# A change to a kernel

A Trainium2 kernel in raw Bass. Each change is traced through the code before it is run; then its result is given, and at the end why.

## The inputs

From the reference program:

~~~python
D_MODEL = 1024
BATCH = 1
SEQ = 256
DEPTH = 1
D_MIX = D_MODEL
GLA_HEADS = 4
GLA_DV = (D_MIX // 2) // GLA_HEADS
GLA_DK = GLA_DV // 2
GLA_LOWRANK = 16
GLA_TAU = 16.0
GLA_CHUNK = 16
ATT_HEADS = 8
ATT_HD = (D_MIX - GLA_HEADS * GLA_DV) // ATT_HEADS
DILATIONS = ((128, 1), (512, 4), (2048, 16))
ATT_BLOCK = 128
N_GROUPS = 4
EXPERTS_PER_GROUP = 8
N_EXPERTS = N_GROUPS * EXPERTS_PER_GROUP
TOP_K = 2
D_FF_EXPERT = 512
MOE_BLOCK = 128
EPS = 1e-6
GLA_QK = GLA_HEADS * GLA_DK
GLA_V = GLA_HEADS * GLA_DV
ATT_W = ATT_HEADS * ATT_HD
IN_SIZES = (GLA_QK, GLA_QK, GLA_V, GLA_V, GLA_LOWRANK, ATT_W, ATT_W, ATT_W)
IN_SPLITS = tuple(sum(IN_SIZES[:i + 1]) for i in range(len(IN_SIZES) - 1))
IN_COLS = sum(IN_SIZES)
CTX_LEN = 256
GRID_W = 64
CHUNK = 64
HG_DK = 128
HG_HEADS = D_MODEL // HG_DK
HG_DV = D_MODEL // HG_HEADS
HG_FDIM = HG_HEADS * HG_DK
HG_VDIM = HG_HEADS * HG_DV
ML_HEADS = 4
ML_DV = D_MODEL // ML_HEADS
ML_DK = ML_DV // 2
ML_QKDIM = ML_HEADS * ML_DK
def setup_inputs(seed=0):
    out = dict(first_inputs(seed))
    for name, value in second_inputs(seed + 1).items():
        if name != "x":
            out[name + "_2"] = value
    return out
def setup_inputs(seed=0):
    import zlib
    import numpy as np
    out = dict(_drawn_inputs(seed))
    spreads = {}
    factors = {'router_group_b': 6.566,
     'router_expert_b': 3.429,
     'ctx_2': 2.771,
     'b_ada_2': 2.693,
     'norm1_g_2': 8.0,
     'norm2_g_2': 11.787,
     'hg_lb_logits_2': 6.852,
     'hg_norm_g_2': 8.0,
     'ml_conv_b_2': 64.0,
     'ml_norm_g_2': 44.694,
     'b_group_2': 20.003,
     'b_router_2': 46.504,
     'final_norm_g_2': 7.995,
     'ml_conv_w_2': 6.702}
    for name, (base, spread) in spreads.items():
        noise = np.random.default_rng([zlib.crc32(name.encode()), seed]).standard_normal(out[name].shape)
        drawn = base * np.exp(spread * noise) if base else spread * noise
        out[name] = jnp.asarray(drawn.astype(out[name].dtype))
    for name, factor in factors.items():
        out[name] = (out[name] * factor).astype(out[name].dtype)
    return out
~~~

## The kernel

This version passes the check below. Parts that the changes do not touch are left out, as marked.

~~~python
from contextlib import ExitStack, contextmanager
import concourse.bass as bass
from concourse import mybir
ALU = mybir.AluOpType
ACT = mybir.ActivationFunctionType
AX_X = mybir.AxisListType.X
F32 = mybir.dt.float32
I32 = mybir.dt.int32
U8 = mybir.dt.uint8
P = 128
D = 1024
T = 256
TT = T // P
KD = D // P
# ... lines 15 to 23 left out
NE, NG, EPG = 32, 4, 8
FF = 512
KF = FF // P
SLOTS = 32
MAXBLK = 2 * T // SLOTS + NE
class Chain:
    def __init__(self, sem):
        self.sem, self.n = sem, 0
# ... lines 32 to 38 left out
def phase(nc, tag):
    sems = []
    with ExitStack() as st:
        def sb(name, shape, dt=F32):
            return st.enter_context(nc.sbuf_tensor(tag + name, shape, dt))
        def sem(name):
            sems.append(nc.alloc_semaphore(tag + name))
            return sems[-1]
        yield st, sb, sem
    nc.clear_and_free_semaphores(sems)
    nc.all_engine_barrier()
def setup(nc, stack):
# ... lines 51 to 54 left out
    c.ring = sb("weight_ring", [P, 6, KD * FF])
    c.h = sb("residual", [P, TT, D])
    c.ident = sb("ident", [P, P])
    c.ones = sb("ones", [P, P])
    c.neg_half = sb("neg_half", [P, 16])
# ... lines 60 to 70 left out
    c.ps = stack.enter_context(nc.psum_tensor("ps", [P, 8, BANK], F32))
    c.vch = Chain(stack.enter_context(nc.semaphore("vector_steps")))
# ... lines 73 to 102 left out
def piece(c, slot, n=FF, k=KD):
    return c.ring[:, slot, 0:k * n].rearrange("p (k n) -> p k n", k=k)
def load_one(c, sp, sems, u, which, W, e=None, third=None):
    e = bass.ds(u, 1) if e is None else e
    slot = 3 * u + which
    if which == 2:
        src = W[2][0, e].rearrange("o (p k) f -> p o (k f)", k=KF)
    else:
        src = W[which][0, e].rearrange("o (p k) f -> p o (k f)", k=KD)
    dst = c.ring[:, slot, :] if u < 2 else third[:, which, :]
    sp.dma_start(dst.rearrange("p (o n) -> p o n", o=1), src).then_inc(sems[slot], 16)
def load_cols(c, sp, sems, slot, w, a):
    sp.dma_start(piece(c, slot), w[0, :, a:a + 512].rearrange("(k p) n -> p k n", p=P)).then_inc(sems[slot], 16)
def row_view(ap, a, b, parts=P):
    return ap[0:1, a:b].to_broadcast([parts, b - a])
PT_GROUPS = [(it, jt, half) for it in range(TT) for jt in range(it + 1) for half in range(2)]
def mixer1(c, t, mod):
    nc, ps, h = c.nc, c.ps, c.h
    with phase(nc, "m1_") as (st, sb, sem):
# ... lines 122 to 127 left out
        stat = sb("stat", [P, 2, 16])
# ... lines 129 to 147 left out
        add = sb("add", [P, TT, T])
# ... lines 149 to 173 left out
        s_sq, s_stat, s_rstd, s_n = sem("squares"), sem("stat"), sem("rstd"), sem("normed")
# ... lines 175 to 209 left out
        def _(sp):
# ... lines 211 to 223 left out
            W = [t[x] for x in ("expert_w1", "expert_w3", "expert_w2")]
            for x in read_order[NX - 6:]:
                sp.wait_ge(*read(x))
                load_one(c, sp, c.s_e1, slots[x] // 3, slots[x] % 3, W)
        @block.gpsimd
        def _(pool):
            link = lambda ins: c.pch(pool, ins)
            pool.memset(c.neg_half[:], -0.5).then_inc(s_zero, 1)
# ... lines 232 to 238 left out
            pool.memset(c.ones[:], 1.0).then_inc(s_iota, 1)
            pool.wait_ge(s_stat, 1)
            pool.wait_ge(s_zero, 1)
            pool.tensor_tensor(stat[:, 1, 0:TT], stat[:, 0, 0:TT], c.neg_half[:, 0:TT], ALU.pow).then_inc(s_rstd, 1)
# ... lines 243 to 246 left out
            pool.dma_start(gn[:], row_view(t["gla_norm_g"], 0, GDV)).then_inc(s_gn, 16)
# ... lines 248 to 252 left out
            pool.tensor_tensor(stat[:, 1, 0:8], stat[:, 0, 0:8], c.neg_half[:, 0:8], ALU.pow).then_inc(s_orstd, 1)
        @block.tensor
        def _(pe):
# ... lines 256 to 290 left out
            def scores(it, heads, bank):
                w = (it + 1) * P
                for a in heads:
                    r = slice((a % 2) * 64, (a % 2) * 64 + 64)
# ... lines 295 to 298 left out
            def p_transposes(g):
                it, jt, half = PT_GROUPS[g]
# ... lines 301 to 305 left out
                for q in range(4):
                    last = pe.transpose(ps[:, g % 4, q * P:(q + 1) * P], src[:, half * 4 + q, jt * P:(jt + 1) * P], c.ident[:])
# ... lines 308 to 322 left out
            def level(l):
# ... lines 324 to 330 left out
                for hh in range(2):
                    for tile in range(TT if l < NLV else 1):
                        for par in range(2):
                            r = slice(par * 64, par * 64 + 64)
# ... lines 335 to 344 left out
            def mod_piece(i):
                pe.wait_ge(*has_come(ADA + i))
                if i == 0:
# ... lines 348 to 350 left out
                    pe.matmul(ps[:, 6, 0:4 * KD], brow[:], each[:].rearrange("k q i r -> k (q i r)"), start=True, stop=False, skip_group_check=True)
                w = piece(c, slots[ADA + i])
                for k in range(KD):
                    j = k % 4
                    last = pe.matmul(ps[32 * j:32 * j + 32, 7, :], mcs[:, k, 32 - 2 * i:64 - 2 * i], w[:, k, :],
                                     start=(i == 0 and k < 4), stop=(i == NP_ - 1 and k >= 4), skip_group_check=True)
                last.then_inc(s_mpart, 1)
            def mod_total():
                pe.wait_ge(s_mptk, 1)
                for q in range(4):
                    last = pe.matmul(ps[:, 6, q * KD:(q + 1) * KD], mpart[:, q * P:(q + 1) * P], pick[:, 0:KD],
                                     start=False, stop=(q == 3), skip_group_check=True)
# ... lines 363 to 416 left out
            def merge(tt, half, ks):
                for k in ks:
                    last = pe.matmul(ps[:, 4 + 2 * half + tt, :], nT[:, k, tt * P:(tt + 1) * P], piece(c, slots[WO + half])[:, k, :],
                                     start=(k == 4), stop=(k == 3))
                return last
            for half in range(2):
                pe.wait_ge(*has_come(WO + half))
# ... lines 424 to 434 left out
            for tt in range(TT):
                pe.wait_ge(s_cT, tt + 1)
                for half in range(2):
                    merge(tt, half, range(4)).then_inc(s_mix, 1)
        @block.scalar
        def _(act):
# ... lines 441 to 449 left out
            act.activation(junk, h[:, 1, :], ACT.Square, accum_out=stat[:, 0, 1:2]).then_inc(s_sq, 1)
            act.wait_ge(s_rstd, 1)
            act.activation(n[:, 1, :], h[:, 1, :], ACT.Copy, scale=stat[:, 1, 1:2]).then_inc(s_n, 1)
# ... lines 453 to 499 left out
            for g, (it, jt, half) in enumerate(PT_GROUPS):
                act.wait_ge(s_PT, g + 1)
                hs = slice(half * 4, half * 4 + 4)
# ... lines 503 to 534 left out
        def _(dve):
# ... lines 536 to 540 left out
            dve.tensor_tensor_reduce(sq[:], h[:, 0, :], h[:, 0, :], 1.0, 0.0, ALU.mult, ALU.add, stat[:, 0, 0:1]).then_inc(s_sq, 1)
            dve.wait_ge(s_sq, 2)
            dve.tensor_scalar(stat[:, 0, 0:TT], stat[:, 0, 0:TT], 1.0 / D, EPS, ALU.mult, ALU.add).then_inc(s_stat, 1)
            dve.wait_ge(s_rstd, 1)
            dve.tensor_scalar(n[:, 0, :], h[:, 0, :], stat[:, 1, 0:1], None, ALU.mult).then_inc(s_n, 1)
# ... lines 546 to 582 left out
            def take_s1(half):
                dve.wait_ge(s_S, half + 2)
                for par in range(2):
                    a = 4 * half + par
                    ins = dve.tensor_tensor(S1[:, a:a + 3:2, :], ps[:, (2, 0)[half] + par, :].rearrange("p (q n) -> p q n", q=2),
# ... lines 588 to 613 left out
            for i in range(2):
                link(dve.tensor_tensor_scan(G[:, i, :], c.ones[:, 0:1].to_broadcast([P, T]), zT[:, i, :],
# ... lines 616 to 649 left out
            for i2 in range(TT):
# ... lines 651 to 653 left out
                link(dve.tensor_reduce(stat[:, 0, i2 * 4:i2 * 4 + 4], sq[:, 0:512].rearrange("p (a n) -> p a n", a=4), AX_X, ALU.add))
            dve.tensor_scalar(stat[:, 0, 0:8], stat[:, 0, 0:8], 1.0 / GDV, EPS, ALU.mult, ALU.add).then_inc(s_ostat, 1)
            dve.wait_ge(s_orstd, 1)
            dve.wait_ge(s_gn, 16)
            for i2 in range(TT):
                o = n[:, i2, 0:512].rearrange("p (a n) -> p a n", a=4)
                link(dve.tensor_tensor(o, o, stat[:, 1, i2 * 4:i2 * 4 + 4][:, :, None].to_broadcast([P, 4, P]), ALU.mult))
                link(dve.tensor_tensor(o, o, gn[:, None, :].to_broadcast([P, 4, P]), ALU.mult))
                dve.tensor_tensor(n[:, i2, 0:512], n[:, i2, 0:512], gr[:, i2, :], ALU.mult).then_inc(s_cat, 1)
            for tt in range(TT):
                for half in range(2):
                    dve.wait_ge(s_mix, 2 * tt + half + 1)
                    link(dve.tensor_tensor(h[:, tt, half * 512:half * 512 + 512], h[:, tt, half * 512:half * 512 + 512],
                                           ps[:, 4 + 2 * half + tt, :], ALU.add))
O_HQ, O_HF, O_HV, O_HG = 0, 1024, 3072, 4096
O_MQ, O_MV, O_MI, O_MG, O_P11, O_P12 = 5120, 6144, 7168, 7184, 8208, 9232
def context(c, t, sb, sem, nT, sq, wide):
    ps = c.ps
# ... lines 672 to 697 left out
    half = sb("ctx_w", [P, 2, KD * 256])
# ... lines 699 to 715 left out
    stat = sb("ctx_stat", [P, 2, TT])
# ... lines 717 to 726 left out
    s_sq, s_rs, s_gm, s_xn = sem("ctx_squares"), sem("ctx_rstd"), sem("ctx_gain"), sem("ctx_normed")
# ... lines 728 to 732 left out
    def sp_group(sp, g):
        a = cols[g]
        sp.dma_start(half[:, g % 2, :].rearrange("p (k n) -> p k n", k=KD),
# ... lines 736 to 751 left out
    def pool_start(pool):
        pool.wait_ge(c.s_small, SMALL)
        pool.tensor_scalar(mcol[:, 1, :], c.modc[:, 1, KD:2 * KD], 1.0, None, ALU.add).then_inc(s_gm, 1)
        pool.wait_ge(s_gm, 1)
        pool.tensor_tensor(mcol[:, 0, :], c.gain2[:, 0, :], mcol[:, 1, :], ALU.mult).then_inc(s_gm, 1)
        pool.wait_ge(s_sq, 2)
        pool.tensor_scalar(stat[:, 0, :], stat[:, 0, :], 1.0 / D, EPS, ALU.mult, ALU.add).then_inc(s_rs, 1)
        pool.wait_ge(s_rs, 1)
        pool.tensor_tensor(stat[:, 1, :], stat[:, 0, :], c.neg_half[:, 0:TT], ALU.pow).then_inc(s_rs, 1)
    def act_squares(act):
        act.wait_ge(s_x, 16)
        for tt in range(TT):
            act.activation(wideF, xc[:, tt, :], ACT.Square, accum_out=stat[:, 0, tt:tt + 1]).then_inc(s_sq, 1)
            if tt == 0:
                act.wait_ge(s_sq, 1)
    def act_scale(act):
        act.wait_ge(s_rs, 2)
        for tt in range(TT):
            act.activation(xc[:, tt, :], xc[:, tt, :], ACT.Copy, scale=stat[:, 1, tt:tt + 1]).then_inc(s_xn, 1)
# ... lines 771 to 777 left out
    def act_rows(act):
        act.wait_ge(s_gm, 2)
# ... lines 780 to 849 left out
    def pe_main(pe, i):
# ... lines 851 to 854 left out
        w = half[:, g % 2, :].rearrange("p (k n) -> p k n", k=KD)
# ... lines 856 to 858 left out
        for j in range(2):
# ... lines 860 to 865 left out
            if kind in ("mv", "hv"):
                mm = pe.matmul(o, c.ones[0:1, :], brow[:, g % 2, :], start=False, stop=True)
# ... lines 868 to 922 left out
        link = lambda ins: c.vch(dve, ins)
        link(dve.memset(Vm[:, :, MDV:VW], 1.0))
        dve.memset(Xc, 0.0).then_inc(s_pad, 1)
    def dve_step(dve, i):
        link = lambda ins: c.vch(dve, ins)
# ... lines 928 to 937 left out
        if i == 2:
            dve.wait_ge(s_ln, 1)
            link(dve.tensor_tensor(LF, LF, az, ALU.subtract))
            one = c.ones[0:MH, 0:1].to_broadcast([MH, T])
# ... lines 942 to 973 left out
        if i in at_step and groups[at_step[i]][0] in ("mk", "hf"):
# ... lines 975 to 988 left out
            else:
# ... lines 990 to 993 left out
                for j in range(2):
# ... lines 995 to 997 left out
                    link(dve.tensor_tensor_scan(fs, fs, c.ones[:, 0:1].to_broadcast([P, T]), 1.0, ALU.mult, ALU.mult))
# ... lines 999 to 1007 left out
def moe(c, t, w, last):
    nc, ps, h = c.nc, c.ps, c.h
    with phase(nc, w["tag"]) as (st, sb, sem):
        NR = NG + NE
        STATIC = NE - 2
        SETS = w["sets"]
        TURNS = STATIC // SETS
        mod = w.get("mod")
        gain, shift = c.egain, c.eshift
        if mod is not None:
# ... lines 1018 to 1022 left out
        stat = sb("stat", [P, 2, 4])
# ... lines 1024 to 1026 left out
        rb = sb("rb", [P, NR])
        gl = sb("group_logits", [P, TT, NG])
        el = sb("expert_logits", [P, TT, NE])
        tri = sb("tri", [P, P])
# ... lines 1031 to 1036 left out
        ghot = sb("ghot", [P, TT, NG])
        gtmp = sb("gtmp", [P, TT, NG])
# ... lines 1039 to 1041 left out
        both = sb("both", [P, TT, NE])
# ... lines 1043 to 1048 left out
        nblk = sb("nblk", [P, NE])
        nblk_i = sb("nblk_i", [P, NE], I32)
        cum = sb("cum", [P, NE])
        base = sb("base", [P, NE])
        cmp = sb("cmp", [1, MAXBLK - NE, NE])
        eid = sb("eid", [1, MAXBLK - NE])
        eid_i = sb("eid_i", [1, MAXBLK], I32)
        npair = sb("npair", [1, 1])
        npair_i = sb("npair_i", [1, 1], I32)
        wide = sb("wide", [P, 8, P])
        srow = sb("srow", [P, 2, T])
        wrow = sb("wrow", [P, 2, T])
        sp_ = sb("slot_of_partition", [P, 1])
        Gt = sb("Gt", [P, TT, SLOTS])
        Gtmp = sb("Gtmp", [P, TT, SLOTS])
        GwT = sb("GwT", [P, T])
        Gw2 = sb("Gw2", [P, T])
        xg = sb("xg", [P, KD, SLOTS])
        xT = sb("xT", [P, KD, SLOTS])
        act_g = sb("act_g", [P, P])
        g = sb("g", [P, KF, 32])
        gT = sb("gT", [P, KF, 32])
# ... lines 1071 to 1077 stand in the diff
        s_hot, s_pos, s_slot, s_rows, s_rtk = (sem(x) for x in ("hot", "pos_done", "slots", "rows_done", "rows_taken"))
        parts = sq[:, 0:T]
        s_table, s_pad, s_part, s_ptk = sem("block_table"), sem("router_padded"), sem("logit_parts"), sem("parts_taken")
        sems = w["sems"]
        s_w1, s_w3, s_w2 = (sems[x::3] for x in range(3))
        s_half = [sem(f"second_half_in{j}") for j in range(4)]
        third = sb("third_set", [P, 3, KD * FF]) if SETS == 3 else None
        s_up, s_gather, s_comb, s_xm, s_down = (sem(x) for x in (
            "up_done", "gather_done", "combine_done", "x_scaled", "down_done"))
        s_silu, s_xg, s_y = sem("silu_done"), sem("x_transposed"), sem("y_taken")
        s_g, s_gT, s_Gt, s_xT, s_Gw = (sem(x) for x in ("g_ready", "gT_ready", "Gt_ready", "xT_ready", "Gw_ready"))
        s_vo = sem("vector_order")
        s_sum, s_end = sem("end_squares"), sem("end_rows")
        s_out = sem("out_done")
        VO = 5 if x is None else 6
        W = [t[w[x]] for x in ("w1", "w3", "w2")]
        acc = lambda tt, a, b: ps[:, a:b, tt * 256:(tt + 1) * 256]
        def count(eng):
            eng.wait_ge(s_table, 1)
            return eng.value_load(npair_i[0:1, 0:1], min_val=1, max_val=(MAXBLK - STATIC) // 2)
        block = st.enter_context(nc.Block())
        @block.sync
# ... lines 1100 to 1117 stand in the diff
                    sp.dma_start(gate_m[32 * m:32 * m + 32, :], row_view(mod, at, at + 256, 32)).then_inc(s_gm, 16)
            for which in w["late"]:
                load_one(c, sp, sems, 1, which, W)
# ... lines 1121 to 1128 stand in the diff
                sp.wait_ge(s_up, done)
                for half in range(2):
                    cs = slice(half * KD * FF // 2, (half + 1) * KD * FF // 2)
                    for which in range(2):
                        sp.dma_start(c.ring[:, 3 * u + which, cs].rearrange("p (o n) -> p o n", o=1),
                                     W[which][0, e].rearrange("o (p k) f -> p o (k f)", k=KD)[:, :, cs]).then_inc((sems[3 * u + which], s_half[2 * u + which])[half], 16)
                sp.wait_ge(s_down, done)
                load_one(c, sp, sems, u, 2, W, e)
            pairs = count(sp)
            er = sp.alloc_register(w["tag"] + "expert")
            def expert_of(i):
                sp.load(er, eid_i[0:1, bass.ds(i, 1)])
                return bass.ds(sp.snap(er), 1)
            with sp.Fori(0, pairs) as q:
                for u in range(2):
                    load_last(u, expert_of(2 * q + (STATIC + u)), 2 * q + (STATIC + u - 1))
            if last:
                o = t["out"].rearrange("b (t p) d -> p (b t) d", p=P)
                for tt in range(TT):
                    sp.wait_ge(s_end, tt + 1)
                    sp.dma_start(o[:, tt, :], n[:, tt, :]).then_inc(s_out, 16)
                sp.wait_ge(s_out, 16 * TT)
            else:
                sp.wait_ge(s_up, 2 * pairs + STATIC)
                for p in (0, 1, 3):
                    m2_load(c, sp, t, p)
                sp.wait_ge(s_down, 2 * pairs + STATIC)
                m2_load(c, sp, t, 2)
        @block.gpsimd
        def _(pool):
# ... lines 1159 to 1172 stand in the diff
            pool.tensor_tensor(stat[:, 1, 0:TT], stat[:, 0, 0:TT], c.neg_half[:, 0:TT], ALU.pow).then_inc(s_rstd, 1)
        @block.tensor
        def _(pe):
            pe.wait_ge(s_n, 2)
            for b in range(4):
                for q in range(4):
# ... lines 1179 to 1185 stand in the diff
                    pe.wait_ge((s_nTa, s_nTd)[(k // 2) % 2], k // 4 + 1)
                j = k % 2
                mm = pe.matmul(ps[RW * j:RW * j + RW, 4, 0:T], rw[:, k, :], nT[:, k, :], start=(k < 2), stop=(k >= KD - 2))
            mm.then_inc(s_part, 1)
            pe.wait_ge(s_g, 1)
            for tt in range(TT):
                mm = pe.matmul(ps[:, 5, tt * RW:(tt + 1) * RW], parts[:, tt * P:(tt + 1) * P], halves, start=True, stop=True)
            mm.then_inc(s_lg, 1)
            def residual():
                for m in range(4):
                    mm = pe.matmul(ps[:, m, :].rearrange("p (t n) -> p t n", t=TT), c.ident[:], h[:, :, m * 256:(m + 1) * 256],
                              start=True, stop=False, skip_group_check=True)
                mm.then_inc(s_comb, 1)
            if x is not None:
# ... lines 1200 to 1210 stand in the diff
                        mm = pe.matmul(ps[32 * j:32 * j + 32, 5, 0:256], Gt[:, tt, :], n[:, tt, j * 256:(j + 1) * 256],
                                       start=(tt == 0), stop=(tt == TT - 1))
                mm.then_inc(s_gather, 1)
            def combine():
                for tt in range(TT):
                    for m in range(4):
                        r = slice(32 * m, 32 * m + 32)
                        mm = pe.matmul(ps[:, m, tt * 256:(tt + 1) * 256], GwT[r, tt * P:(tt + 1) * P], y[r, :],
                                       start=False, stop=False, skip_group_check=True)
                mm.then_inc(s_comb, 1)
            pe.wait_ge(s_Gt, 1)
            gather()
            def expert(i, q, u):
                here = c.ring[:, 3 * u:3 * u + 3, :] if u < 2 else third[:]
                w13 = here[:, 0:2, :].rearrange("p w (k f) -> p w k f", k=KD)
                w2 = here[:, 2, :].rearrange("p (k f) -> p k f", k=KF)
                known = isinstance(i, int)
                pe.wait_ge(s_xT, i + 1)
                pe.wait_ge(s_g, i + 1)
                for k in range(KD):
# ... lines 1231 to 1236 stand in the diff
                            pe.wait_ge(s_w3[u], 16 * q + (16 * TURNS + 16))
                        else:
                            pe.wait_ge(s_half[2 * u], 16 * q + 16)
                            pe.wait_ge(s_half[2 * u + 1], 16 * q + 16)
                    for j in range(4):
# ... lines 1242 to 1247 stand in the diff
                    if x is not None:
                        x.pe_taken(pe)
                    residual()
                elif x is not None and known:
                    x.pe_early(pe, i)
                pe.wait_ge(s_Gt, i + 2)
                pe.wait_ge(s_y, i + 1)
                gather()
                if not first:
                    pe.wait_ge(s_Gw, i + 1)
                    combine()
                    if x is not None and known and not second:
                        x.pe_main(pe, i)
                pe.wait_ge(s_gT, i + 1)
                pe.wait_ge(s_xg, i + 2)
                pe.wait_ge(s_w2[u], 16 * q + 16 if known else 16 * q + (16 * TURNS + 16))
                for j in range(KF):
                    for m in range(4):
                        mm = pe.matmul(ps[32 * m:32 * m + 32, 5, 0:256], gT[:, j, :],
                                       w2[:, j, m * 256:(m + 1) * 256], start=(j == 0), stop=(j == KF - 1))
# ... lines 1268 to 1273 left out
                if x is not None and second:
# ... lines 1275 to 1278 left out
            for i in range(STATIC):
                expert(i, i // SETS, i % SETS)
            pairs = count(pe)
            with pe.Fori(0, pairs) as q:
                for u in range(2):
                    expert(2 * q + (STATIC + u), q, u)
            pe.wait_ge(s_Gw, 2 * pairs + (STATIC + 1))
            pe.wait_ge(s_y, 2 * pairs + (STATIC + 1))
            combine()
        @block.scalar
        def _(act):
            junk = nT[:, 0:4].rearrange("p k n -> p (k n)")
            act.activation(junk, h[:, 1, :], ACT.Square, accum_out=stat[:, 0, 1:2]).then_inc(s_sq, 1)
            act.wait_ge(s_rstd, 1)
            act.activation(n[:, 1, :], h[:, 1, :], ACT.Copy, scale=stat[:, 1, 1:2]).then_inc(s_n, 1)
            act.wait_ge(c.s_gain, w["gains"])
            for b in (0, 2):
                act.wait_ge(s_tr, b + 1)
                for k in (2 * b, 2 * b + 1):
                    src = ps[:, b, (k % 2) * T:(k % 2 + 1) * T]
                    if mod is None:
# ... lines 1300 to 1303 left out
            if x is not None:
# ... lines 1305 to 1308 left out
            if x is not None:
# ... lines 1310 to 1312 left out
            gated = ACT.Silu if x is None else ACT.Sigmoid
            act.activation(act_g[:], c.ones[:], gated).then_inc(s_y, 1)
            def expert(i):
                known = isinstance(i, int)
                act.wait_ge(s_up, i + 1)
# ... lines 1318 to 1320 left out
                if x is not None and known:
# ... lines 1322 to 1326 left out
                second = known and i == 1
                if x is not None and second:
                    take_y()
                    x.act_gates(act)
                if x is not None and known:
                    x.act_main(act, i)
                if mod is None and not second:
                    take_y()
            for i in range(STATIC):
                expert(i)
            pairs = count(act)
            with act.Fori(0, pairs) as q:
                for u in range(2):
                    expert(2 * q + (STATIC + u))
            act.wait_ge(s_comb, 2 * pairs + (STATIC + 1))
            for tt in range(TT):
                act.activation(nT[:, 4 * tt:4 * tt + 3, :], acc(tt, 0, 3), ACT.Square, accum_out=part[:, tt, 0:1]).then_inc(s_sum, 1)
            if not last:
                for tt in range(TT):
                    act.wait_ge(s_end, tt + 1)
                    act.activation(n[:, tt, :], h[:, tt, :], ACT.Square, accum_out=c.hsq[:, tt:tt + 1]).then_inc(s_out, 1)
        @block.vector
        def _(dve):
            link = lambda ins: c.vch(dve, ins)
            dve.tensor_tensor_reduce(sq[:], h[:, 0, :], h[:, 0, :], 1.0, 0.0, ALU.mult, ALU.add, stat[:, 0, 0:1]).then_inc(s_sq, 1)
            dve.wait_ge(s_sq, 2)
            dve.tensor_scalar(stat[:, 0, 0:TT], stat[:, 0, 0:TT], 1.0 / D, EPS, ALU.mult, ALU.add).then_inc(s_stat, 1)
            dve.wait_ge(s_rstd, 1)
            dve.tensor_scalar(n[:, 0, :], h[:, 0, :], stat[:, 1, 0:1], None, ALU.mult).then_inc(s_n, 1)
            dve.wait_ge(c.s_gain, w["gains"])
            for b in (1, 3):
                dve.wait_ge(s_tr, b + 1)
                for k in (2 * b, 2 * b + 1):
                    src = ps[:, b, (k % 2) * T:(k % 2 + 1) * T]
                    if mod is None:
                        ins = dve.tensor_scalar(nT[:, k, :], src, gain[:, 0, k:k + 1], None, ALU.mult)
# ... lines 1363 to 1369 stand in the diff
                dve.transpose(xg[:], ps[:, 5, 0:256].rearrange("p (s k) -> p k s", k=KD)).then_inc(s_xg, 1)
                dve.wait_ge(s_xg, j + 1)
                if mod is None:
                    dve.tensor_tensor(xT[:], xg[:], by_k(gain), ALU.mult).then_inc(s_xT, 1)
                else:
                    dve.tensor_tensor(xT[:], xg[:], by_k(gain), ALU.mult).then_inc(s_xm, 1)
                    dve.wait_ge(s_xm, j + 1)
                    dve.tensor_tensor(xT[:], xT[:], by_k(shift), ALU.add).then_inc(s_xT, 1)
            dve.wait_ge(s_part, 1)
            dve.tensor_copy(parts, ps[:, 4, 0:T]).then_inc(s_g, 1)
            dve.wait_ge(s_lg, 1)
            logits = ps[:, 5, 0:TT * RW].rearrange("p (t n) -> p t n", t=TT)
            dve.tensor_tensor(gl[:], logits[:, :, 0:NG], rb[:, None, 0:NG].to_broadcast([P, TT, NG]), ALU.add).then_inc(s_lgtk, 1)
            dve.tensor_tensor(el[:], logits[:, :, NE:RW], rb[:, None, NG:NR].to_broadcast([P, TT, NE]), ALU.add).then_inc(s_lgtk, 1)
            dve.wait_ge(s_lgtk, 2)
            dve.wait_ge(s_iota, 1)
            wide_of = lambda x, m: x[:, :, None].to_broadcast([P, TT, m])
            row_of = lambda x, m: x[:, None, 0:m].to_broadcast([P, TT, m])
            def first_max(vals, m, vmax, tmp, idx, onehot):
                link(dve.tensor_reduce(vmax, vals, AX_X, ALU.max))
                link(dve.tensor_tensor(tmp, vals, wide_of(vmax, m), ALU.is_lt))
                link(dve.scalar_tensor_tensor(tmp, tmp, 1000.0, row_of(ie, m), ALU.mult, ALU.add))
                link(dve.tensor_reduce(idx, tmp, AX_X, ALU.min))
                link(dve.tensor_tensor(onehot, row_of(ie, m), wide_of(idx, m), ALU.is_equal))
            first_max(gl[:], NG, gm[:], gtmp[:], gidx[:], ghot[:])
            dve.tensor_tensor(gtmp[:], gl[:], wide_of(gm, NG), ALU.subtract).then_inc(s_gd, 1)
            link(dve.tensor_scalar(ghot[:], ghot[:], 1.0, 1e30, ALU.subtract, ALU.mult))
            by_group = lambda v: v[:].rearrange("p t (g e) -> p (t g) e", g=NG)
            link(dve.tensor_tensor(by_group(em), by_group(el), ghot[:].rearrange("p t g -> p (t g)")[:, :, None].to_broadcast([P, TT * NG, EPG]), ALU.add))
            first_max(em[:], NE, topv[:, 0, :], etmp[:], topi[:], hot[:, 0])
            link(dve.scalar_tensor_tensor(em[:], hot[:, 0], -3e30, em[:], ALU.mult, ALU.add))
            first_max(em[:], NE, topv[:, 1, :], etmp[:], topi[:], hot[:, 1])
            dve.tensor_tensor(both[:], hot[:, 0], hot[:, 1], ALU.add).then_inc(s_hot, 1)
            dve.tensor_tensor(gate[:, 0, :], topv[:, 1, :], topv[:, 0, :], ALU.subtract).then_inc(s_vd, 1)
            dve.wait_ge(s_ge, 1)
            link(dve.tensor_reduce(gprob[:], gtmp[:], AX_X, ALU.add))
            link(dve.tensor_scalar(ip_i[:], ip_i[:], SLOTS - 1, None, ALU.bitwise_and))
            dve.wait_ge(s_pos, 1)
            link(dve.tensor_copy(pos[:], ps[:, 4, 0:2 * NE].rearrange("p (t e) -> p t e", t=TT)))
# ... lines 1409 to 1414 stand in the diff
            link(dve.tensor_scalar(nblk[:], nblk_i[:], 1.0, None, ALU.subtract))
            link(dve.tensor_tensor_scan(cum[:], c.ones[:, 0:NE], nblk[:], 0.0, ALU.mult, ALU.add))
            link(dve.tensor_tensor(base[:], cum[:], nblk[:], ALU.subtract))
            link(dve.tensor_tensor(base[:], base[:], ie[:], ALU.subtract))
            take_x(0)
            link(dve.tensor_scalar(base[:], base[:], float(SLOTS), float(SLOTS * (NE - 1)), ALU.mult, ALU.add))
            link(dve.tensor_scalar(over[:], pos[:], float(SLOTS), None, ALU.is_ge))
            link(dve.tensor_tensor(over[:], over[:], row_of(base, NE), ALU.mult))
            link(dve.scalar_tensor_tensor(pos[:], row_of(ie, NE), float(SLOTS), pos[:], ALU.mult, ALU.add))
            link(dve.tensor_tensor(pos[:], pos[:], over[:], ALU.add))
            for ch in range(2):
                link(dve.tensor_tensor(etmp[:], hot[:, ch], pos[:], ALU.mult))
                link(dve.tensor_reduce(slot[:, ch, :], etmp[:], AX_X, ALU.add))
            def one_hots(link):
                for tt in range(TT):
                    ins = dve.tensor_scalar(Gtmp[:, tt, :], ie[:], slot[:, 0, tt:tt + 1], None, ALU.is_equal)
                link(ins)
                for tt in range(TT):
                    ins = dve.scalar_tensor_tensor(Gt[:, tt, :], ie[:], slot[:, 1, tt:tt + 1], Gtmp[:, tt, :], ALU.is_equal, ALU.add)
                ins.then_inc(s_Gt, 1)
            dve.wait_ge(s_ve, 1)
# ... lines 1436 to 1446 left out
            link(dve.tensor_scalar(slot[:], slot[:], -float(SLOTS), None, ALU.add))
# ... lines 1448 to 1450 left out
            link(dve.tensor_scalar(slot[:], slot[:], -float(SLOTS), None, ALU.add))
            link(dve.tensor_copy(sp_[:], ip_i[:]))
            def rows():
                dve.wait_ge(s_rows, 1)
                if x is not None:
# ... lines 1456 to 1459 left out
            def block_table():
# ... lines 1461 to 1463 left out
                link(dve.tensor_scalar(eid_i[:, NE:], eid[:], float(NE - 1), None, ALU.min))
                link(dve.tensor_copy(eid_i[:, 0:NE], ie[0:1, :]))
                link(dve.tensor_scalar(npair[:], cum[0:1, NE - 1:NE], float(NE + 1 - STATIC), None, ALU.add))
                link(dve.tensor_copy(npair_i[:], npair[:]))
                dve.tensor_scalar(npair_i[:], npair_i[:], 1, None, ALU.logical_shift_right).then_inc(s_table, 1)
            def expert(i):
# ... lines 1470 to 1473 left out
                if x is not None:
# ... lines 1475 to 1497 left out
                step(VO - 1, dve.tensor_scalar(slot[:], slot[:], -float(SLOTS), None, ALU.add))
                dve.wait_ge(s_Gw, i + 2)
                step(VO, dve.tensor_scalar(sp_[:], sp_[:], float(SLOTS), None, ALU.add))
                if x is not None and isinstance(i, int):
# ... lines 1502 to 1504 left out
                if mod is not None:
                    dve.wait_ge(s_down, i + 1)
                    dve.tensor_tensor(y[:], ps[:, 5, 0:256], gate_m[:], ALU.mult).then_inc(s_y, 1)
            if mod is not None:
                dve.wait_ge(s_gm, 64)
            for i in range(STATIC):
                expert(i)
            pairs = count(dve)
            with dve.Fori(0, pairs) as q:
                for u in range(2):
                    expert(2 * q + (STATIC + u))
            dve.wait_ge(s_comb, 2 * pairs + (STATIC + 1))
# ... lines 1517 to 1521 left out
            link(dve.tensor_reduce(stat[:, 0, 0:TT], part[:], AX_X, ALU.add))
            dve.tensor_scalar(stat[:, 0, 0:TT], stat[:, 0, 0:TT], 1.0 / D, EPS, ALU.mult, ALU.add).then_inc(s_stat, 1)
            dve.wait_ge(s_rstd, 2)
            dve.wait_ge(s_frow, 16)
            by_m = lambda ap: ap.rearrange("p (m n) -> p m n", m=4)
            for tt in range(TT):
                dst = n[:, tt, :] if last else h[:, tt, :]
                dve.scalar_tensor_tensor(by_m(dst), acc(tt, 0, 4), stat[:, 1, tt:tt + 1], by_m(frow[:]), ALU.mult, ALU.mult).then_inc(s_end, 1)
# ... lines 1530 to 1535 left out
def mixer2(c, t, mod):
    nc, ps, h = c.nc, c.ps, c.h
    with phase(nc, "m2_") as (st, sb, sem):
# ... lines 1539 to 1543 left out
        S, C, mctx, lb, oml = c.S, c.C, c.mctx, c.lb, c.oml
# ... lines 1545 to 1548 left out
        FT = sb("FT", [P, 4128 + 2048])
# ... lines 1550 to 1552 left out
        s4, s5 = c.ring[:, 4, :], c.ring[:, 5, :]
# ... lines 1554 to 1565 left out
        gate_in = FT[:, 0:4 * D].rearrange("p (t h n) -> p t h n", t=TT, h=2)[:, :, 1, :]
# ... lines 1567 to 1588 left out
        stat = sb("stat", [P, 2, 16])
# ... lines 1590 to 1594 left out
        tri = sb("tri", [P, 2, P])
# ... lines 1596 to 1600 left out
        s_gm, s_stat, s_rstd, s_n, s_tr, s_nT, s_nTp = (sem(a) for a in ("gain", "stat", "rstd", "normed", "n_tr", "nT", "nT_permuted"))
# ... lines 1602 to 1609 left out
        s_tri, s_kq, s_mbk, s_mx, s_E, s_pt, s_num, s_r, s_cmb = (sem("ml_" + a) for a in (
            "tri", "kq", "M_row", "max_done", "E", "PT", "num", "r", "combined"))
# ... lines 1612 to 1617 left out
        def queries_of(l, x, tile):
# ... lines 1619 to 1621 left out
            return bass.AP(at.tensor, at.offset, [list(at.ap[0])] + [r_ for r_ in runs if r_[1] > 1])
# ... lines 1623 to 1647 left out
        def _(sp):
# ... lines 1649 to 1651 left out
            W = [t[x] for x in ("w_gate_2", "w_up_2", "w_down_2")]
            sp.wait_ge(s_B, 8)
            load_one(c, sp, c.s_e2, 0, 2, W)
            load_one(c, sp, c.s_e2, 1, 0, W)
            sp.wait_ge(s_yt, 8)
            load_one(c, sp, c.s_e2, 1, 1, W)
            sp.wait_ge(s_eg, 1)
            load_one(c, sp, c.s_e2, 1, 2, W)
            sp.wait_ge(s_out, 2)
            load_one(c, sp, c.s_e2, 0, 0, W)
            sp.wait_ge(s_out, 4)
            load_one(c, sp, c.s_e2, 0, 1, W)
        @block.gpsimd
        def _(pool):
            link = lambda ins: c.pch(pool, ins)
            b = t["b_in_2"]
            def bias_row(q):
                a = M2_PIECES[(6, 7, 8, 9, 12, 13, 14, 15)[q]][1]
                pool.dma_start(bv[:, q % 2, :], row_view(b, a, a + 512)).then_inc(s_bv[q % 2], 16)
            pool.tensor_scalar(mcol[:, 1, :], c.modc[:, 0, KD:2 * KD], 1.0, None, ALU.add).then_inc(s_gm, 1)
            pool.wait_ge(s_gm, 1)
            pool.tensor_tensor(mcol[:, 0, :], mcol[:, 0, :], mcol[:, 1, :], ALU.mult).then_inc(s_gm, 1)
            pool.wait_ge(s_stat, 1)
            pool.tensor_tensor(stat[:, 1, 0:TT], stat[:, 0, 0:TT], c.neg_half[:, 0:TT], ALU.pow).then_inc(s_rstd, 1)
            pool.dma_start(hrow, row_view(t["hg_norm_g_2"], 0, D)).then_inc(s_hrow, 16)
            bias_row(0)
            bias_row(1)
            link(pool.memset(tri[:], 1.0))
            pool.affine_select(out=tri[:, 0, :], in_=tri[:, 0, :], compare_op=ALU.is_ge, fill=0.0, base=0,
                               pattern=[[1, P]], channel_multiplier=-1).then_inc(s_tri, 1)
            pool.affine_select(out=tri[:, 1, :], in_=tri[:, 1, :], compare_op=ALU.is_ge, fill=0.0, base=0,
# ... lines 1683 to 1698 left out
            pool.tensor_tensor(stat[:, 1, :], stat[:, 0, :], c.neg_half[:], ALU.pow).then_inc(s_yr, 1)
            pool.wait_ge(s_y, 2)
            pool.dma_start(grow_m, row_view(t["ml_norm_g_2"], 0, D)).then_inc(s_grow, 16)
# ... lines 1702 to 1709 left out
            pool.tensor_tensor(mstat[:, 1, :], mstat[:, 0, :], c.neg_half[:, 0:8], ALU.pow).then_inc(s_ymr, 1)
            pool.dma_start(g1, row_view(mod, 2 * D, 3 * D)).then_inc(s_g1, 16)
# ... lines 1712 to 1717 left out
        def _(pe):
# ... lines 1719 to 1749 left out
            def unit(m):
# ... lines 1751 to 1759 left out
                for q in range(4):
                    x = hg * 4 + q
                    for tile in range(TT):
                        o = ps[:, 2 * (m % 3) + tile, q * P:(q + 1) * P]
                        this, other = slice(tile * P, (tile + 1) * P), slice(P - tile * P, T - tile * P)
# ... lines 1765 to 1803 left out
            for hg in range(2):
                for tile in range(TT):
                    this = slice(tile * P, (tile + 1) * P)
# ... lines 1807 to 1872 left out
            for m, (d, a) in enumerate(munits):
# ... lines 1874 to 1876 left out
                for tile in range(TT):
                    this = slice(tile * P, (tile + 1) * P)
# ... lines 1879 to 1908 left out
            for half in range(2):
                w = arrived(pe, 24 + half)
                for tile in range(TT):
                    for k in range(KD):
                        mm = pe.matmul(ps[:, 4 + 2 * half + tile, :], yT[:, k, tile * P:(tile + 1) * P], w[:, k, :],
# ... lines 1914 to 1916 left out
        def _(act):
            act.wait_ge(s_gm, 2)
# ... lines 1919 to 1942 left out
            for l in range(2, NLV):
                for hg in range(2):
                    act.wait_ge(s_kr, 2 * (l - 2) + hg + 1)
                    hs = slice(hg * 4, hg * 4 + 4)
# ... lines 1947 to 1952 left out
            act.activation(gate, gate_in, ACT.Silu).then_inc(s_silu, 1)
# ... lines 1954 to 2019 left out
        def _(dve):
            link = lambda ins: c.vch(dve, ins)
            dve.tensor_scalar(stat[:, 0, 0:TT], c.hsq[:], 1.0 / D, EPS, ALU.mult, ALU.add).then_inc(s_stat, 1)
            dve.wait_ge(s_rstd, 1)
            for tt in range(TT):
                dve.tensor_scalar(n[:, tt, :], h[:, tt, :], stat[:, 1, tt:tt + 1], None, ALU.mult).then_inc(s_n, 1)
# ... lines 2026 to 2055 left out
            def heads(hg):
                return slice(hg * 4, hg * 4 + 4)
# ... lines 2058 to 2079 left out
            def tokens(j):
# ... lines 2081 to 2084 left out
                cs = slice((q % 2) * 512, (q % 2) * 512 + 512)
                dst = V[:, tile, cs] if j < 4 else gate_in[:, tile, cs]
                dve.tensor_tensor(dst, ps[:, 6 + j % 2, :], bv[:, q % 2, :], ALU.add).then_inc(s_ttk, 1)
                if tile == 1:
                    dve.wait_ge(s_ttk, j + 1)
                    dve.tensor_copy(mark[:], c.ones[:, 0:1]).then_inc(s_bvu, 1)
# ... lines 2091 to 2147 left out
            one = c.ones[0:MH, 0:1].to_broadcast([MH, T])
# ... lines 2149 to 2158 left out
            for hg in range(2):
                for tile in range(TT):
# ... lines 2161 to 2164 left out
                    link(dve.tensor_reduce(stat[:, 0, tile * 8 + hg * 4:tile * 8 + hg * 4 + 4],
                                           sqs.rearrange("p (a n) -> p a n", a=4), AX_X, ALU.add))
            dve.tensor_scalar(stat[:, 0, :], stat[:, 0, :], 1.0 / HDV, EPS, ALU.mult, ALU.add).then_inc(s_ys, 1)
# ... lines 2168 to 2173 left out
            for tile in range(TT):
                yv = y[:, tile, :].rearrange("p (a n) -> p a n", a=HH)
                link(dve.tensor_tensor(yv, yv, stat[:, 1, tile * 8:tile * 8 + 8][:, :, None].to_broadcast([P, HH, HDV]), ALU.mult))
# ... lines 2177 to 2179 left out
            def values(j):
# ... lines 2181 to 2191 left out
                if tile == 1 and q < 2:
                    dve.wait_ge(s_vtk, j + 1)
                    dve.tensor_copy(mark[:], c.ones[:, 0:1]).then_inc(s_bvu, 1)
# ... lines 2195 to 2217 left out
            for m, (d, a) in enumerate(munits):
# ... lines 2219 to 2222 left out
                for tile in range(TT):
                    this = slice(tile * P, (tile + 1) * P)
                    ins = dve.tensor_tensor(e[:, tile, this], e[:, tile, this], tri[:, d, :], ALU.mult)
# ... lines 2226 to 2252 left out
            for tile in range(TT):
                for a in range(MH):
                    hv = slice(a * MDV, (a + 1) * MDV)
# ... lines 2256 to 2274 left out
            for half in range(2):
                cs = slice(half * 512, half * 512 + 512)
                for tile in range(TT):
                    dve.wait_ge(s_out, 2 * half + tile + 1)
                    link(dve.tensor_tensor(hx, ps[:, 4 + 2 * half + tile, :], g1[:, cs], ALU.mult))
                    link(dve.tensor_tensor(h[:, tile, cs], h[:, tile, cs], hx, ALU.add))
EXPERTS_1 = dict(tag="e1_", g="norm2_g", gw="router_group_w", gb="router_group_b", ew="router_expert_w",
                 eb="router_expert_b", w1="expert_w1", w3="expert_w3", w2="expert_w2", fg="final_norm_g")
EXPERTS_2 = dict(tag="e2_", g="norm2_g_2", gw="w_group_2", gb="b_group_2", ew="w_router_2",
                 eb="b_router_2", w1="w_gate_2", w3="w_up_2", w2="w_down_2", fg="final_norm_g_2")
def two_blocks(nc, t, mod):
    with ExitStack() as stack:
        c = setup(nc, stack)
        mixer1(c, t, mod)
        with ExitStack() as st:
# ... lines 2290 to 2293 left out
            moe(c, t, dict(EXPERTS_1, sets=2, gains=GAIN, sems=c.s_e1, late=(0, 1), context=True), False)
            mixer2(c, t, mod)
        moe(c, t, dict(EXPERTS_2, sets=3, gains=3 * GAIN, mod=mod[0:1, :], sems=c.s_e2, late=()), True)
# ... lines 2297 to 2318 left out
~~~

## The check

Each version is built for the chip and then run in the instruction-level simulator with its race detector on. The run must end, and the outputs must be finite and agree with the reference within bounds. A version can fail by a data race, a semaphore race, a deadlock, NaN or inf, wrong values, a read of memory that it has not written, or a refusal by the build. The simulator fills memory that was never written with NaN and refuses most reads of bytes that still belong to an earlier tile. The race detector takes semaphore waits and drains, with what follows from them, as order. Queue order serves between TensorE's matmuls and transposes, except in the row-tile case below; on another engine it does not order a compute instruction's write after an earlier compute instruction's read, whatever the distance. It also counts as data races, when nothing orders them, two engines on one PSUM bank and 32-partition quadrant, reads included; two matmuls from different row tiles of one tiling mode into one bank and quadrant; and two Pool instructions in which different Q7 cores both read or both write the same 16 partitions, the cores being counted from each operand's start partition. A wait on an engine's compute instruction covers its earlier compute instructions. Most reads of SBUF or PSUM bytes last written under another tensor's name are refused, padding included.

## Change 1, to the kernel above

~~~diff
--- before.py
+++ after.py
@@ -1071,7 +1071,8 @@
         halves = gT[:, 0:2, :].rearrange("p a n -> p (a n)")
         y = sb("y", [P, 256])
         x = context(c, t, sb, sem, nT, sq, wide) if "context" in w else None
-        s_router, s_frow, s_gm = sem("router_in"), sem("final_row_in"), sem("gate_in")
+        s_router, s_rb, s_frow, s_gm = sem("router_in"), sem("router_bias_in"), sem("final_row_in"), sem("gate_in")
+        s_first, s_uph, s_tot = [sem(f"first_half_in{j}") for j in range(2)], sem("half_up_done"), sem("totals_done")
         s_sq, s_stat, s_rstd, s_n = sem("squares"), sem("stat"), sem("rstd"), sem("normed")
         s_tr, s_nTa, s_nTd, s_lg, s_lgtk = sem("tr"), sem("nT_even"), sem("nT_odd"), sem("lg_done"), sem("lg_taken")
         s_gd, s_ge, s_vd, s_ve, s_iota = (sem(x) for x in ("gdiff", "gexp", "vdiff", "vexp", "iota"))
@@ -1100,18 +1101,26 @@
         def _(sp):
             sp.dma_start(rw[:, :, NE:RW], t[w["ew"]][0].rearrange("(k p) e -> p k e", p=P)).then_inc(s_router, 16)
             sp.dma_start(rw[:, :, 0:NG], t[w["gw"]][0].rearrange("(k p) e -> p k e", p=P)).then_inc(s_router, 16)
-            sp.dma_start(rb[:, 0:NG], row_view(t[w["gb"]], 0, NG)).then_inc(s_router, 16)
-            sp.dma_start(rb[:, NG:NR], row_view(t[w["eb"]], 0, NE)).then_inc(s_router, 16)
             if x is not None:
                 x.sp_start(sp)
             def load_expert(u, e, done):
-                if done is not None:
-                    sp.wait_ge(s_up, done)
-                load_one(c, sp, sems, u, 0, W, e, third)
-                load_one(c, sp, sems, u, 1, W, e, third)
+                if done == 1:
+                    for half in range(2):
+                        sp.wait_ge((s_uph, s_up)[half], 1)
+                        cs = slice(half * KD * FF // 2, (half + 1) * KD * FF // 2)
+                        for which in range(2):
+                            sp.dma_start(c.ring[:, which, cs].rearrange("p (o n) -> p o n", o=1),
+                                         W[which][0, e].rearrange("o (p k) f -> p o (k f)", k=KD)[:, :, cs]).then_inc((s_first, sems)[half][which], 16)
+                else:
+                    if done is not None:
+                        sp.wait_ge(s_up, done)
+                    load_one(c, sp, sems, u, 0, W, e, third)
+                    load_one(c, sp, sems, u, 1, W, e, third)
                 if done is not None:
                     sp.wait_ge(s_down, done)
                 load_one(c, sp, sems, u, 2, W, e, third)
+            for i in range(2, SETS):
+                load_expert(i, bass.ds(i, 1), None)
             if mod is not None:
                 for m in range(4):
                     at = 5 * D + m * 256
@@ -1121,8 +1130,8 @@
             if x is not None:
                 x.sp_late(sp)
             sp.dma_start(frow[:], t[w["fg"]].rearrange("(o d) -> o d", o=1).to_broadcast([P, D])).then_inc(s_frow, 16)
-            for i in range(2, STATIC):
-                load_expert(i % SETS, bass.ds(i, 1), i - SETS + 1 if i >= SETS else None)
+            for i in range(SETS, STATIC):
+                load_expert(i % SETS, bass.ds(i, 1), i - SETS + 1)
                 if x is not None:
                     x.sp_step(sp, i)
             def load_last(u, e, done):
@@ -1159,14 +1168,16 @@
             link = lambda ins: c.pch(pool, ins)
             pool.memset(rw[:, :, NG:NE], 0.0).then_inc(s_pad, 1)
             pool.tensor_tensor(halves, c.ident[:, 0:RW], c.ident[:, RW:P], ALU.add).then_inc(s_pad, 1)
+            pool.wait_ge(s_stat, 1)
+            pool.tensor_tensor(stat[:, 1, 0:TT], stat[:, 0, 0:TT], c.neg_half[:, 0:TT], ALU.pow).then_inc(s_rstd, 1)
+            pool.dma_start(rb[:, 0:NG], row_view(t[w["gb"]], 0, NG)).then_inc(s_rb, 16)
+            pool.dma_start(rb[:, NG:NR], row_view(t[w["eb"]], 0, NE)).then_inc(s_rb, 16)
             link(pool.iota(ie[:], [[1, NE]], base=0, channel_multiplier=0, allow_small_or_imprecise_dtypes=True))
             link(pool.iota(ibx[:], [[1, MAXBLK - NE]], base=0, channel_multiplier=0, allow_small_or_imprecise_dtypes=True))
             link(pool.iota(ip_i[:], [[0, 1]], base=0, channel_multiplier=1))
             link(pool.memset(tri[:], 1.0))
             pool.affine_select(out=tri[:], in_=tri[:], compare_op=ALU.is_gt, fill=0.0, base=0,
                                pattern=[[1, P]], channel_multiplier=-1).then_inc(s_iota, 1)
-            pool.wait_ge(s_stat, 1)
-            pool.tensor_tensor(stat[:, 1, 0:TT], stat[:, 0, 0:TT], c.neg_half[:, 0:TT], ALU.pow).then_inc(s_rstd, 1)
             if x is not None:
                 x.pool_start(pool)
             pool.wait_ge(s_stat, 2)
@@ -1179,7 +1190,7 @@
                     k, tt = 2 * b + q // 2, q % 2
                     mm = pe.transpose(ps[:, b, q * P:(q + 1) * P], n[:, tt, k * P:(k + 1) * P], c.ident[:])
                 mm.then_inc(s_tr, 1)
-            pe.wait_ge(s_router, 64)
+            pe.wait_ge(s_router, 32)
             pe.wait_ge(s_pad, 2)
             for k in range(KD):
                 if k % 2 == 0:
@@ -1200,11 +1211,10 @@
                 x.pe_transposes(pe)
             pe.wait_ge(s_hot, 1)
             pe.wait_ge(s_iota, 1)
-            pe.matmul(ps[:, 4, 0:NE], tri[:], both[:, 0, :], start=True, stop=True)
-            pe.matmul(ps[:, 4, NE:2 * NE], c.ones[:], both[:, 0, :], start=True, stop=False)
-            pe.matmul(ps[:, 4, NE:2 * NE], tri[:], both[:, 1, :], start=False, stop=True)
-            pe.matmul(ps[:, 4, 2 * NE:3 * NE], c.ones[:], both[:, 0, :], start=True, stop=False)
-            pe.matmul(ps[:, 4, 2 * NE:3 * NE], c.ones[:], both[:, 1, :], start=False, stop=True).then_inc(s_pos, 1)
+            pe.matmul(ps[:, 4, 0:2 * NE], tri[:], both[:].rearrange("p t e -> p (t e)"), start=True, stop=False, skip_group_check=True)
+            pe.matmul(ps[:, 4, NE:2 * NE], c.ones[:], both[:, 0, :], start=False, stop=True, skip_group_check=True).then_inc(s_pos, 1)
+            pe.matmul(ps[:, 4, 2 * NE:3 * NE], c.ones[:], both[:, 0, :], start=True, stop=False, skip_group_check=True)
+            pe.matmul(ps[:, 4, 2 * NE:3 * NE], c.ones[:], both[:, 1, :], start=False, stop=True, skip_group_check=True).then_inc(s_tot, 1)
             def gather():
                 for tt in range(TT):
                     for j in range(4):
@@ -1231,6 +1241,9 @@
                     if known and k == 0:
                         pe.wait_ge(s_w1[u], 16 * q + 16)
                         pe.wait_ge(s_w3[u], 16 * q + 16)
+                        if i == SETS:
+                            pe.wait_ge(s_first[0], 16)
+                            pe.wait_ge(s_first[1], 16)
                     elif not known and k % 4 == 0:
                         if k == 0:
                             pe.wait_ge(s_w1[u], 16 * q + (16 * TURNS + 16))
@@ -1242,6 +1255,8 @@
                         mm = pe.matmul(ps[32 * j:32 * j + 32, 4, 0:256].rearrange("p (w f) -> p w f", w=2),
                                        xT[:, k, :], w13[:, :, k, j * P:(j + 1) * P],
                                        start=(k == 0), stop=(k == KD - 1))
+                    if known and i == 0 and k == KD // 2 - 1:
+                        mm.then_inc(s_uph, 1)
                 mm.then_inc(s_up, 1)
                 first, second = known and i == 0, known and i == 1
                 if first:
@@ -1363,7 +1378,7 @@
                     else:
                         ins = dve.tensor_scalar(nT[:, k, :], src, gain[:, 0, k:k + 1], shift[:, 0, k:k + 1], ALU.mult, ALU.add)
                 ins.then_inc(s_nTd, 1)
-            dve.wait_ge(s_router, 64)
+            dve.wait_ge(s_rb, 32)
             by_k = lambda v: v[:, 1, :, None].to_broadcast([P, KD, SLOTS])
             def take_x(j):
                 dve.wait_ge(s_gather, j + 1)
@@ -1409,6 +1424,7 @@
             for tt in range(TT):
                 ins = dve.tensor_scalar(Gt[:, tt, :], ie[:], pos[:, tt, 0:1], both[:, tt, 0:1], ALU.is_equal, ALU.mult)
             ins.then_inc(s_Gt, 1)
+            dve.wait_ge(s_tot, 1)
             link(dve.tensor_scalar(nblk[:], ps[:, 4, 2 * NE:3 * NE], float(SLOTS - 1), float(SLOTS), ALU.add, ALU.max))
             link(dve.tensor_copy(nblk_i[:], nblk[:]))
             link(dve.tensor_scalar(nblk_i[:], nblk_i[:], SLOTS.bit_length() - 1, None, ALU.logical_shift_right))
~~~

### Trace

1. The hunks, in order.
- H1: new semaphores s_rb, s_first[0..1], s_uph, s_tot.
- H2: the two `rb` DMAs leave SP, so s_router totals 32. `load_expert` gains a `done == 1` branch: ring slots 0 and 1 in two halves, waits s_uph and s_up, increments s_first and sems. A loop `range(2, SETS)` is issued early.
- H3: the later load loop runs `range(SETS, STATIC)`.
- H4: Pool's first `pow` on `stat` moves up; the `rb` DMAs are issued from Pool on s_rb.
- H5: PE waits s_router 32.
- H6: five matmuls into `ps[:, 4]` become four; s_pos moves to the second, s_tot sits on the fourth.
- H7: PE waits s_first[0], s_first[1] when `i == SETS`.
- H8: s_uph incremented by expert 0's matmul at k = 3.
- H9: DVE waits s_rb 32 instead of s_router 64.
- H10: DVE waits s_tot before the `nblk` read of `ps[:, 4, 64:96]`.

2. Router loads (H2, H5, H9). Two `rw` DMAs give 16 + 16 = 32, and PE waits the full 32. Two `rb` DMAs give s_rb 32, and `dve.wait_ge(s_rb, 32)` precedes the `gl` and `el` additions that read `rb`. Did DVE need s_router for `rw`? No printed DVE line reads `rw`. Pool issues broadcast DMAs of the same `row_view` form with full increments of 16; the source repeats, the destination does not.

3. Pool order (H4). Pool now waits s_stat 1 before the iotas. s_stat follows s_sq 2, which DVE and ACT produce at the start without any wait on s_iota, so no cycle forms. The `pow` reads `stat[:, 0]` behind s_stat and writes `stat[:, 1]`; its neighbours write `halves` (in gT) and `rb`, disjoint memory. All operands start at partition 0, so each Q7 core keeps its own 16 partitions. s_rstd still gets increment 1 here and increment 2 behind `wait_ge(s_stat, 2)`.

4. Which loads change (H2, H3). SETS = 2: `range(2, 2)` is empty; the loop runs i = 2..29 with done = i − 1; i = 2 has u = 0, done = 1. SETS = 3: i = 2 loads `third` with done None, now earlier; i = 3 has u = 0, done = 1; i = 29 has u = 2, done = 27. In both cases `done == 1` means u = 0, so `c.ring[:, which, cs]` is slots 0 and 1 and `sems[which]` equals s_w1[0], s_w3[0]. `third` is written by these DMAs under its own name before expert 2 reads it, behind sems[6..8].

5. Half loads against expert 0's reads. KD·FF = 4096; half 0 is columns 0..2047, which is k = 0..3 in `w13`. s_uph is on the last matmul (j = 3) at k = 3, and a wait on it covers the earlier matmuls, so the reads of k = 0..3 are over before the write. Half 1 (k = 4..7) waits s_up 1, the k = 7 matmul. The two increments sit on different instructions. The write-after-read is closed by those two waits.

6. Half loads against expert SETS's reads. For i = SETS, q = 1, u = 0: PE waits s_w1[0] ≥ 32 and s_w3[0] ≥ 32. Each has 16 from the preload and 16 from half 1, total 32 as before; later trips (i = 4, q = 2, 48) are unchanged, and the dynamic waits `16 * TURNS + 16` keep their totals. Half 0 is covered by s_first[0], s_first[1] ≥ 16, one DMA each. Could the preload still be in flight with half 1? Half 1 follows s_up 1, which follows PE's wait for 16. No ambiguity remains.

7. Values of H6. Matmul A writes columns 0..63 with `start=True`: tri·both0 and tri·both1. Matmul B adds ones·both0 onto 32..63, where A set the bits. The sums equal the old ones. Matmul C, `start=True`, clears the bank's bits but not data, as the Trainium skill, "PSUM — Partial Sum Buffer", states; columns 0..63 are finished by then. C overwrites 64..95 and D adds. Output width 64 fits the bank. Numerically the rewrite holds.

8. Who is on bank 4 after s_pos? Before the change s_pos sat on the last of the five matmuls, so PE had left bank 4 when DVE passed `dve.wait_ge(s_pos, 1)`. Now the sequence is:
- PE: A, B (s_pos → 1), C, D (s_tot → 1), with no wait between B and C.
- DVE: `dve.wait_ge(s_pos, 1)`, then `link(dve.tensor_copy(pos[:], ps[:, 4, 0:2 * NE]...))`, then the `Gt` writes, then `dve.wait_ge(s_tot, 1)`.

Is the copy ordered with C and D? The wait on B covers A and B only. The s_tot wait comes after the copy in DVE's program. In the other direction PE waits on nothing from DVE between B and C; its next wait, `pe.wait_ge(s_Gt, 1)`, comes after D. Earlier DVE waits (s_part, s_lg, s_ge) relate to instructions before A. So the copy reads bank 4, columns 0..63, partitions 0..127, while C and D write bank 4, columns 64..95, partitions 0..127: the same bank and all four quadrants, two engines, no order. The same Trainium skill page states that a different address in the same bank and quadrant still collides, and the check counts two engines on one bank and quadrant as a data race. The missing order holds on every schedule. The lines from the copy to the s_tot wait are all printed, in the kernel and the diff context, so no unseen wait lies between. This is a PSUM bank conflict.

9. The `nblk` read (H10). `dve.wait_ge(s_tot, 1)` orders it after D. PE's next writes to bank 4 are expert 0's up matmuls behind `pe.wait_ge(s_xT, 1)`; s_xT comes from `take_x(0)`, after the `nblk` instruction on DVE, and covers it. `gather()` uses bank 5. This access is safe on both sides.

10. Deadlock and resources. SP's wait on s_uph precedes only loads for expert SETS onward; expert 0's weights are preloaded, and s_uph needs nothing SP issues later. Five semaphores are added per phase; the full count cannot be formed because allocation lines are left out. No SBUF tensor is added. In the first `moe` call `x.pe_transposes` and other context steps are partly left out and are not altered by the diff.

11. Weighing. The load, semaphore and Pool changes close in steps 2 to 6, and the arithmetic in step 7. One fault stands: DVE's copy of `ps[:, 4, 0:64]` after s_pos is unordered with matmuls C and D into `ps[:, 4, 64:96]`. It is met in the routing of the first `moe` call, before any expert runs. The forecast is a data race reported as a PSUM bank conflict on bank 4.

Verdict before the run: it fails with a data race (chance of passing: 5 in 100).

### Result

The version failed with a data race.

~~~text
PsumBankConflict: PSUM bank conflict (core 0): DVE READ(ps) and the earlier PE WRITE(ps) both use PSUM bank 4, partitions 0-31, and nothing orders them: the earlier instruction is PE instruction #503 and engine DVE is only synchronized with PE instructions through #501.
Prior Instruction I-1461 :  PE Matmult out=[dt.float32@ps_set+2112:[[4096, 128], [1, 32]]] in=[dt.float32@e1_both_set+32:[[64, 128], [1, 32]], dt.float32@ones_set:[[128, 128], [1, 128]]] start_tensor_calc=False stop_tensor_calc=True tile_size=(128, 128) tile_position=(0, 0)  update:S[e1_totals_done]++1
Current Instruction I-4943 : DVE TensorCopy wait:S[e1_pos_done]>=1 out=[dt.float32@e1_pos_set:[[64, 128], [1, 64]]] in=[dt.float32@ps_set+2048:[[4096, 128], [1, 64]]]  update:S[vector_steps]++1
~~~

## Trying a fix

Step 8 found this: the current instruction is the `pos` copy behind `e1_pos_done`; the prior is matmul D (`e1_totals_done`), PE #503. DVE knows PE only through #501, matmul B. C and D therefore need the copy finished first, which `s_Gt` already proves.

~~~diff
--- before.py
+++ after.py
@@ -1214,6 +1214,4 @@
             pe.matmul(ps[:, 4, 0:2 * NE], tri[:], both[:].rearrange("p t e -> p (t e)"), start=True, stop=False, skip_group_check=True)
             pe.matmul(ps[:, 4, NE:2 * NE], c.ones[:], both[:, 0, :], start=False, stop=True, skip_group_check=True).then_inc(s_pos, 1)
-            pe.matmul(ps[:, 4, 2 * NE:3 * NE], c.ones[:], both[:, 0, :], start=True, stop=False, skip_group_check=True)
-            pe.matmul(ps[:, 4, 2 * NE:3 * NE], c.ones[:], both[:, 1, :], start=False, stop=True, skip_group_check=True).then_inc(s_tot, 1)
             def gather():
                 for tt in range(TT):
@@ -1230,4 +1228,6 @@
                 mm.then_inc(s_comb, 1)
             pe.wait_ge(s_Gt, 1)
+            pe.matmul(ps[:, 4, 2 * NE:3 * NE], c.ones[:], both[:, 0, :], start=True, stop=False, skip_group_check=True)
+            pe.matmul(ps[:, 4, 2 * NE:3 * NE], c.ones[:], both[:, 1, :], start=False, stop=True, skip_group_check=True).then_inc(s_tot, 1)
             gather()
             def expert(i, q, u):
~~~

The first `s_Gt` increment follows the copy on DVE, so C and D now start after that read, and `s_tot` still orders the `nblk` read. DVE raises `s_Gt` before it waits for `s_tot`, so no cycle forms. Expert 0 still waits for `s_xT`, behind `nblk`. No count or space changes. A hidden fault in the moved loads or left-out context lines is the remaining risk. Chance of passing: 88 in 100.

The patched version passed the check.

The run confirms that the `s_Gt` wait closes the conflict and that this order does not deadlock; the patched version was not run on a chip. The patch cures the fault: PE starts the totals only after the `pos` copy has read bank 4. It gives up the overlap of the totals with that copy and with the two `Gt` writes, and keeps the early `s_pos`.

## Why change 1 failed

Two engines must be kept apart per PSUM bank and 32-partition quadrant, whatever the address: the message reports the conflict for disjoint columns, and the Trainium skill, "PSUM — Partial Sum Buffer", states the rule. That page reports a collision error and mostly wrong data for the colliding reader on trn2, so on a chip the run can end with that error and a wrong `pos` when the accesses overlap (not run). Before the change `s_pos` sat on the last of the five matmuls, so the wait for it covered them all.

The trace in hindsight. Step 8 decided it: it found no wait on PE between the second and third matmul, and applied the bank and quadrant rule to disjoint columns. Step 10 is wrong in one detail: SP's wait on `s_uph` precedes not only the later expert loads but also the `x.sp_step` calls, the `m2_load` calls and the output stores. Step 6 (the preload's 16), step 8 (which instruction raises `s_ge`) and step 10 (semaphore count, context steps) rested partly on left-out lines.

The patched version keeps the half loads, the Pool reordering, the new semaphores and all four matmuls in bank 4. Its pass bears out, for the check, the conclusions of steps 2 to 7 and that of step 10 on deadlock, with the third and fourth matmuls now behind `s_Gt`. It also bears out step 9, since `nblk` is still read from bank 4 behind `s_tot`.

To carry over. When a semaphore increment moves earlier in a run of matmuls so that a PSUM reader can start sooner, list the matmuls left after the increment and check that none writes the bank and quadrant being read unless a wait orders it after the read; disjoint columns of one bank do not separate two engines.
